# A change to a kernel

A Trainium2 kernel in raw Bass. Each change is traced through the code before it is run; then its result is given, and at the end why.

## The inputs

From the reference program:

~~~python
D_MODEL = 1024
BATCH = 1
SEQ = 512
DEPTH = 2
GRID_W = 64
CTX_LEN = 256
N_EVEN = (DEPTH + 1) // 2
N_ODD = DEPTH // 2
N_MOD = 6
ATT_WIDTH = D_MODEL // 2
HY_WIDTH = D_MODEL - ATT_WIDTH
ATT_V_DIM = 128
ATT_HEADS = ATT_WIDTH // ATT_V_DIM
ATT_QK_DIM = ATT_V_DIM // 2
Q_COLS = ATT_HEADS * 2 * ATT_QK_DIM
K_COLS = ATT_HEADS * 2 * ATT_QK_DIM
V_COLS = ATT_HEADS * ATT_V_DIM
KV_START = Q_COLS
HY_START = Q_COLS + K_COLS + V_COLS
HY_COLS = 3 * HY_WIDTH
IN_COLS = HY_START + HY_COLS
Q_BLOCK = 128
ROPE_BASE = 10000.0
HY_POS_EMB = 33
HY_FILTER_HIDDEN = 64
HY_SHORT_CONV = 3
HY_DECAY_TARGET = 1e-2
HY_FAST_DECAY_PCT = 0.3
HY_SLOW_DECAY_PCT = 1.5
HY_FILTER_STD = 0.005
POOL_WINDOWS = (2, 4, 8, 16)
POOL_GROUPS = len(POOL_WINDOWS)
POOL_GROUP_DIM = D_MODEL // POOL_GROUPS
D_FF = 4 * D_MODEL
NORM_EPS = 1e-6
SUBLN_EPS = 1e-5
LRU_WIDTH = D_MODEL
LRU_BLOCKS = 8
LRU_BLOCK_W = LRU_WIDTH // LRU_BLOCKS
CONV_W = 4
LRU_C = 8.0
MLA_HEADS = 8
QK_NOPE = 128
QK_ROPE = 64
def setup_inputs(seed=0):
    out = dict(first_inputs(seed))
    for name, value in second_inputs(seed + 1).items():
        if name != "x":
            out[name + "_2"] = value
    return out
def setup_inputs(seed=0):
    import zlib
    import numpy as np
    out = dict(_drawn_inputs(seed))
    spreads = {}
    factors = {'norm1_g': 3.292,
     'mix_b_out': 6.543,
     'lam_q1': 7.462,
     'lam_k1': 3.005,
     'lam_q2': 8.0,
     'lam_k2': 6.724,
     'subln_g': 5.003,
     'hy_conv_b': 8.0,
     'hy_pos_b1': 8.0,
     'hy_freq1': 8.0,
     'hy_pos_b2': 7.807,
     'hy_freq2': 8.0,
     'pool_scale': 4.847,
     'conv_b_2': 4.994,
     'lru_ba_2': 47.095,
     'lru_bx_2': 21.934,
     'q_norm_g_2': 8.0,
     'kv_norm_g_2': 8.0,
     'final_norm_g_2': 26.456}
    for name, (base, spread) in spreads.items():
        noise = np.random.default_rng([zlib.crc32(name.encode()), seed]).standard_normal(out[name].shape)
        drawn = base * np.exp(spread * noise) if base else spread * noise
        out[name] = jnp.asarray(drawn.astype(out[name].dtype))
    for name, factor in factors.items():
        out[name] = (out[name] * factor).astype(out[name].dtype)
    return out
~~~

## The kernel

This version passes the check below. Parts that the changes do not touch are left out, as marked.

~~~python
import math
import numpy as np
import concourse.bass as bass
from concourse import mybir
D, T, C = 1024, 512, 256
P = 128
KD = D // P
FF = 4 * D
F2 = -(-8 * D // (3 * 256)) * 256
SLOT = 2048
RING = 3
ADA_COLS = 384
# ... lines 13 to 15 left out
MODS_N = 6 * D // P
# ... lines 17 to 22 left out
POOL = (2, 4, 8, 16)
PAD = max(POOL) // 2
POOL_COLS = P - 2 * PAD
POOL_N = -(-T // POOL_COLS)
def pool_from(i):
    return min(max(POOL_COLS * i - PAD, 0), T - P)
# ... lines 29 to 67 left out
def make_stages():
    stages, slot, evac, staged, taken = [], 0, 0, 0, 0
    for i, s in enumerate(_STAGES):
        st = Stage(i, *s)
        st.slot0, st.evac0, st.staged0, st.taken0 = slot, evac, staged, taken
# ... lines 73 to 79 left out
    for (i, s), count in zip(late, (1, 1, 3, 3, 5, 5, 3, 3, 3, 2, 1)):
# ... lines 81 to 83 left out
    for n, first in enumerate((5, 9, 18)):
        section = [(st, s) for st in stages[first:first + 4] for s in range(st.slots)][1:-1]
        for i, (st, s) in enumerate(section):
            at, to = (MODS_N * j // len(section) for j in (i, i + 1))
# ... lines 88 to 91 left out
        self.index, self.st, self.g0 = index, st, st.slot0
# ... lines 93 to 96 left out
        self.sem = ctx.enter_context(nc.semaphore(name))
        self.step, self.raised, self.seen = step, 0, {}
    def next(self, me, n=1):
        self.seen[me.name] = self.seen.get(me.name, 0) + n
        return self.seen[me.name] * self.step
# ... lines 102 to 104 left out
        self.done = Signal(nc, ctx, f"{name}_done")
    def count(self, ins, sig):
        sig.raised += 1
        self.last = (sig, sig.raised)
        return ins
    def own(self):
        sig, n = self.last
        return sig.sem, n * sig.step
def build(nc, a, out):
# ... lines 114 to 118 left out
    with ctx:
        base0 = (nc.sbuf_base + 31) // 32 * 32
        total = (nc.sbuf_bytes_remaining - 64) // 4
        ctx.enter_context(nc.sbuf_tensor("slab", [P, total], f32))
        cursor = [base0]
        def place(name, shape, dt=f32, at=None):
            size = 4 * int(np.prod(shape[1:]))
            where = cursor[0] if at is None else at
            if at is None:
                cursor[0] += (size + 31) // 32 * 32
                assert cursor[0] <= base0 + 4 * total, (name, cursor[0])
            return nc.alloc_sbuf_tensor_at(name, list(shape), dt, offset=where)
        h = place("residual", [P, KD, T])
        first_at = cursor[0]
        first_home = place("first_rows", [P, CTX_ADA_N, ADA_COLS])
        xh = place("x_hi", [P, KD, T], f32r, at=first_at)
        taps_sum = place("taps_sum", [P, 4, T], at=first_at + 4 * 4 * T)
        cursor[0] = first_at + 4 * KD * T
# ... lines 137 to 142 stand in the diff
        wh_at = cursor[0]
        wh = place("w_hi", [P, RING, SLOT], f32r)
        ring_f = place("ring_f32", [P, RING, 4, T], at=wh_at)
        small_at = cursor[0]
        small = place("small", [P, 8, T])
        big_at = cursor[0]
        big = place("big", [P, 32, T])
        ada_at = cursor[0]
        ada_w = place("ada_w", [P, 2, D])
        cond_row = place("cond_row", [P, D])
        extra = place("extra", [P, 6, T], at=ada_at)
        staging = place("staging", [P, 2, T])
        rstd = place("rstd", [P, T])
        sq = place("squares", [P, 2, T])
        t1 = place("t1", [P, T])
        ones = place("ones", [P, P])
# ... lines 159 to 163 left out
        mods = place("mods", [P, 2, 48])
# ... lines 165 to 167 left out
        gain = place("gain", [P, 8])
        gainc = place("gain_ctx", [P, 8])
        decay4 = place("lru_decay", [P, 16])
        cols = place("cols", [P, 32])
# ... lines 172 to 182 left out
        lamp, eps6, eps5, lame, neglam, postg = (cols[:, 0:2], cols[:, 2:3], cols[:, 3:4], cols[:, 4:6],
# ... lines 184 to 188 left out
        ps = ctx.enter_context(nc.psum_tensor("psum", [P, 8, T], f32))
        def B(i, n=T):
            return ps[:, i, 0:n]
# ... lines 192 to 194 left out
        def S(name, step=1):
            if name not in signals:
                signals[name] = Signal(nc, ctx, name, step)
            return signals[name]
        def L(name):
            return S(name, 16)
# ... lines 201 to 203 left out
        taken, hid_hi_ready = S("taken"), S("hid_hi_ready")
        slot_done = S("slot_done")
# ... lines 206 to 220 left out
        mixed, mlp1, mlp2 = stages[0:5], stages[5:9], stages[9:13]
        apart = (0, 1, mixed[4].slot0, mixed[4].slot0 + 1)
        hybrid = [stages[13:22], stages[22:31]]
        sites = [Site(n, *x) for n, x in enumerate((
# ... lines 225 to 231 left out
        sum_added = S("sum_added")
# ... lines 233 to 274 left out
        def fill_of(n):
            return uses1[2 * n:2 * n + 2] if 2 * n < len(uses1) else (None, None)
        for n, (hd, q) in enumerate(steps1):
            for name in (*fill_of(n), ("osum", hd - 1) if hd and q == 1 else None):
                if name:
                    fill_at[name] = len(fill_at) + 1
        fill_at["osum", HEADS1 - 1] = len(fill_at) + 1
        pool_band = small[:, 0:5, :].rearrange("p a t -> p (a t)")[:, 0:len(POOL) * POOL_N * POOL_COLS]
# ... lines 283 to 288 stand in the diff
            me = engines["sync"]
            me.e = eng
            def load(dst, src, sig):
                me.count(eng.dma_start(dst, src).then_inc(L(sig).sem, 16), L(sig))
            def load_first_ada(n):
                b = n % ADA_DEEP
                if n >= ADA_DEEP:
# ... lines 296 to 298 left out
            def load_slot(st, s):
                g = st.slot0 + s
                if g >= RING:
                    eng.wait_ge(slot_done.sem, g - RING + 1)
                eng.dma_start(raw[:, g % RING, 0:st.floats], a["w%d" % st.index][s]).then_inc(w_loaded[g % RING].sem, 16)
            def load_stage(st, first=0):
                for s in range(first, st.slots):
                    load_slot(st, s)
            load(vec[:], a["vec"], "vec_loaded")
# ... lines 308 to 336 left out
            load(dft_in, a["dft_in"].rearrange("(k p) f -> p k f", p=P), "dft_loaded")
            eng.wait_ge(slot_done.sem, hy.slot0 + 6)
            load(dft_back, a["dft_back"].rearrange("k p t -> p k t"), "dft_back_loaded")
            eng.wait_ge(staging_used.sem, out1.staged0)
            for r in range(2):
                load(filter_w[64 * r:64 * r + 64], a["pos_w3"].rearrange("p (a n) -> p a n", a=2), "filter_w_loaded")
            eng.wait_ge(S("taps_used").sem, 4)
            load_slot(out1, 0)
            eng.wait_ge(S("fill_out").sem, fill_at["k", 1, 1, 1])
            load_slot(out1, 1)
            eng.wait_ge(S("conv_out").sem, 4)
            load(cond_row[:], a["c_row"], "row_loaded")
            load_stage(out1, 2)
            load_slot(mlp1[0], 0)
            load_slot(mlp1[0], 1)
            load_slot(mlp1[0], 2)
            load_slot(mlp1[0], 3)
            load(small[:, 4, :].bitcast(i32), a["pos2"], "pos2_loaded")
            load_stage(mlp1[0], 4)
            load_stage(mlp1[1])
# ... lines 357 to 367 stand in the diff
                load_stage(st, 2 if st is mlp2[0] else 0)
            for l in range(2):
                load_slot(hybrid[l][0], 0)
                load_slot(hybrid[l][0], 1)
                load_slot(hybrid[l][0], 2)
                load(small[:, 0:4, :], a["lru_w"][l].rearrange("p (a n) -> p a n", a=4), "lru_loaded")
                for st in hybrid[l][:4]:
                    load_stage(st, 3 if st is hybrid[l][0] else 0)
                load_slot(hybrid[l][4], 0)
                load_slot(hybrid[l][4], 1)
                for pair in range(HEADS2 // 2):
                    if pair:
                        eng.wait_ge(S("proj_out").sem, 9 * (4 * l + pair))
                    load(w_q, a["w_uq"][l, pair].rearrange("k p n -> p k n"), "proj_loaded")
                    load(w_k, a["w_ukv"][l, pair, :, 0:256], "proj_loaded")
                    load(w_v, a["w_ukv"][l, pair, :, 256:512], "proj_loaded")
                load_stage(hybrid[l][4], 2)
                if l == 0:
                    eng.wait_ge(S("values2").sem, HEADS2)
                    load(cond_row[:], a["c2_row"], "row_loaded")
# ... lines 388 to 392 left out
            eng.wait_ge(L("stored").sem, 16 * (KD))
# ... lines 394 to 424 left out
        def _(eng):
            me = engines["tensor"]
            me.e = eng
            mm = nc.tensor.matmul
# ... lines 429 to 470 left out
            def first_ada(n):
                eng.wait_ge(first_loaded[n % ADA_DEEP].sem, 32 * (n // ADA_DEEP + 1))
                for kk in range(KD):
                    q, at = 32 * (kk % 4), kk % 4 * ADA_COLS
# ... lines 475 to 483 left out
            def row_sums(site=None):
                eng.wait_ge(sum_added.sem, sum_added.next(me, 2 * (KD - 1) if site is merged else KD - 1))
                if site is merged:
                    mm(B(6), ones[:], t1[:], start=True, stop=False)
                    mm(B(6), eps_ones[:], first_sum, start=False, stop=True)
                    ins = mm(B(5), ones[:], first_sum, start=True, stop=True)
                else:
                    ins = mm(B(6), ones[:], t1[:], start=True, stop=True)
                me.count(ins.then_inc(S("ssq_ready").sem, 1), S("ssq_ready"))
# ... lines 493 to 516 left out
            def first_sum_of(n):
                eng.wait_ge(S("sq_summed").sem, 1 if n == T else 2)
                mm(B(6 if n == T else 7, n), ones[:], first_norms[n][0], start=True, stop=True).then_inc(S("first_summed").sem, 1)
            eng.wait_ge(S("consts_ready").sem, S("consts_ready").next(me))
            me.count(mm(ps[:, 6, 0:2], ones[0:64, :], lamp[0:64, :], start=True, stop=True).then_inc(S("lam_sums").sem, 1), S("lam_sums"))
# ... lines 522 to 543 left out
            eng.wait_ge(L("ident_loaded").sem, L("ident_loaded").next(me))
# ... lines 545 to 554 left out
            def fill_free():
                eng.wait_ge(S("fill_read").sem, S("fill_out").raised)
# ... lines 557 to 563 left out
            def filter_layer(n):
                fill_free()
                if n == 0:
                    eng.wait_ge(L("filter_loaded").sem, L("filter_loaded").next(me, 4))
# ... lines 568 to 577 left out
            def taps(t, half):
                fill_free()
                if t == 0 and half == 0:
                    eng.wait_ge(L("filter_w_loaded").sem, L("filter_w_loaded").next(me, 2))
# ... lines 582 to 584 left out
            def spectrum(of, part, f, odd):
                fill_free()
                if of == "u":
                    if (part, f, odd) == (0, 0, 0):
                        eng.wait_ge(L("dft_loaded").sem, L("dft_loaded").next(me))
# ... lines 590 to 593 left out
                at = 256 * part + f * P
# ... lines 595 to 606 left out
            def back(j):
                if j == 0:
                    eng.wait_ge(S("product_ready").sem, 2)
                    eng.wait_ge(L("dft_back_loaded").sem, L("dft_back_loaded").next(me))
                    eng.wait_ge(S("exp1").sem, 2 * len(steps1))
                    eng.wait_ge(S("turned1").sem, len(steps1))
                for odd in range(2):
                    at = slice(256 * odd, 256 * odd + 256)
# ... lines 615 to 625 left out
            for n, (hd, q) in enumerate(steps1):
# ... lines 627 to 637 left out
                for j in range(KEYS1 // P):
                    ins = nc.tensor.transpose(ps[:, 4 + j // 4, (j % 4) * P:(j % 4 + 1) * P],
                                              rows1(n)[:, j * P:(j + 1) * P], ident[:])
                me.count(ins.then_inc(S("turns1").sem, 1), S("turns1"))
                fill(fill_of(n)[1])
                if hd and q == 1:
                    osum1()
            values1(HEADS1 - 1)
            back(0)
            osum1()
            for j in range(1, 4):
# ... lines 649 to 671 stand in the diff
                    ins = mm(ps[:, 5 + n % 2, to], pool_z[:, i, n * P:(n + 1) * P], pool_band[:, g, i, 0:to.stop - to.start],
# ... lines 673 to 678 stand in the diff
                pool_window(2 * g)
                pool_window(2 * g + 1)
            mlp(mlp2)
            for l in range(2):
                products(hybrid[l][0], xh, xl)
                eng.wait_ge(L("lru_loaded").sem, L("lru_loaded").next(me))
                gates = [(st, s) for st in hybrid[l][1:4] for s in range(st.slots)]
                for n, (st, s) in enumerate(gates):
                    if n < KD:
                        t, bank = n, 4 + 2 * (n % 2)
# ... lines 689 to 691 left out
                        mm(B(bank), LRU_W[:, t, :], big[:, t, :], start=True, stop=True)
                        mm(B(bank + 1), LRU_W[:, 8 + t, :], big[:, t, :], start=True, stop=True).then_inc(S("gates_out").sem, 1)
                    if n == KD:
                        eng.wait_ge(S("latents_squared").sem, l + 1)
                        for k in range(2):
                            mm(B(4), ones[:], sq[:, k, :], start=k == 0, stop=k == 1)
                        mm(B(5), ones[:], latent2, start=True, stop=True).then_inc(S("latents_summed").sem, 1)
# ... lines 699 to 702 left out
                def proj2(pair, o):
                    if o == 0:
                        eng.wait_ge(L("proj_loaded").sem, L("proj_loaded").next(me, 3))
# ... lines 706 to 718 left out
                def scores2(i):
# ... lines 720 to 729 left out
                    mm(ps[:, 2 + n % 3, q * P:keys], ident_b, causal_b, start=False, stop=True).then_inc(S("scores2").sem, 1)
# ... lines 731 to 766 left out
        def _(eng):
# ... lines 768 to 770 left out
            def first_squares(tiles, n, at, loaded):
                for k, x in enumerate(tiles):
                    if k in loaded:
                        eng.wait_ge(L(loaded[k]).sem, 16)
                    if k >= 3 or at and k:
                        eng.wait_ge(S("sq_added").sem, at + k - 2 if k >= 3 else at)
                    act(sq[:, k % 2, 0:n] if k else first_norms[n][0], x, ACT.Square).then_inc(S("sq_ready").sem, 1)
            def first_scale(n, bank, i):
                eng.wait_ge(S("first_summed").sem, i)
                act(first_norms[n][1], B(bank, n), ACT.Sqrt, bias=eps6, scale=1.0 / D).then_inc(S("first_rooted").sem, 1)
            def row_copy(n):
                eng.wait_ge(ada_cols.sem, n + 1)
                act(first_rows[:, n, :], ps[:, n, 0:ADA_COLS], ACT.Copy).then_inc(ada_used.sem, 1)
            def norm_his(outs, tiles):
                for o, x in zip(outs, tiles):
                    eng.wait_ge(S("y_ready").sem, S("y_ready").next(me))
                    me.count(act(o, x, ACT.Copy).then_inc(S("hi_ready").sem, 1), S("hi_ready"))
                    eng.wait_ge(*me.own())
            def row_sigmoid(n):
                eng.wait_ge(L("row_loaded").sem, 16 * n)
# ... lines 791 to 797 stand in the diff
                        eng.wait_ge(sum_added.sem, before + 2 * m - 2)
                    act(sq[:, 0, :] if m else first_sum, h[:, m, :], ACT.Square)
                    act(sq[:, 1, :] if m else t1[:], h[:, m, :], ACT.Square,
                        scale=V("final_g", m)).then_inc(part_squared.sem, 1)
                else:
                    if m >= 3:
                        eng.wait_ge(sum_added.sem, before + m - 2)
# ... lines 805 to 810 stand in the diff
                eng.wait_ge(S("root_used").sem, S("root_ready").raised)
                eng.wait_ge(S("ssq_ready").sem, S("ssq_ready").next(me))
                me.count(act(rstd[:], B(6), ACT.Sqrt, bias=eps12[:] if site is merged else eps6,
                             scale=1.0 / D).then_inc(S("root_ready").sem, 1), S("root_ready"))
                if site is merged:
                    act(first_root, B(5), ACT.Sqrt, bias=eps6, scale=1.0 / D).then_inc(S("first_root").sem, 1)
            def scaled_his(site):
                root(site)
                split_hi(site.g0 + 2)
                shift = mods[:, site.buf, site.col:site.col + KD]
                for k in range(KD):
# ... lines 822 to 828 left out
                    me.count(act(xh[:, k, :], sq[:, k % 2, :], ACT.Identity, bias=shift[:, k:k + 1]).then_inc(S("hi_ready").sem, 1), S("hi_ready"))
                    eng.wait_ge(*me.own())
                eng.wait_ge(scaled.sem, 2 * site.index + 2)
            def split_hi(g):
# ... lines 833 to 835 left out
                act(wh[:, r, 0:st.floats], raw[:, r, 0:st.floats], ACT.Copy).then_inc(w_hi_ready.sem, 1)
# ... lines 837 to 853 left out
            def lru_in(s, o, r, dst):
                if s == 0:
                    return act(dst, sq[:, o, :], ACT.Identity, bias=shift_out[:, o:o + 1])
                return act(dst, B(2 * r + o), ACT.Copy)
            def angle_sine(st, s):
                if st is mlp1[1] and s in (2, 4):
                    eng.wait_ge(S("angles2").sem, S("angles2").next(me))
                    at = small[:, 5 if s == 2 else 6, :]
                    me.count(act(at, at, ACT.Sin).then_inc(S("sines2").sem, 1), S("sines2"))
            def mlp(section, site=None):
                for st in section:
                    if st is section[-1]:
                        ready_root()
                    for s in range(st.slots):
                        g, r = st.slot0 + s, (st.slot0 + s) % 2
                        split_ahead(st, s)
# ... lines 870 to 876 stand in the diff
                            for o in range(2):
                                q = st.staged0 + 2 * s + o
                                eng.wait_ge(staging_used.sem, q - 1)
                                if g in site_of:
                                    ins = act(staging[:, q % 2, :], sq[:, o, :], ACT.Relu, bias=shift_out[:, o:o + 1])
                                else:
                                    ins = act(staging[:, q % 2, :], B(2 * r + o), ACT.Relu)
# ... lines 884 to 886 left out
                        elif st.name == "gateup":
                            if g in site_of:
                                ins = act(staging[:, s % 2, :], sq[:, 0, :], ACT.Silu, bias=shift_out[:, 0:1])
# ... lines 890 to 894 left out
                            act(hid_h[:, s, :], t1[:], ACT.Copy).then_inc(hid_hi_ready.sem, 1)
            eng.wait_ge(L("vec_loaded").sem, L("vec_loaded").next(me))
# ... lines 897 to 901 left out
            me.count(act(sp[:, 0, :], sp[:, 1, :], ACT.Exp, scale=-1.0).then_inc(S("sp_exp").sem, 1), S("sp_exp"))
            eng.wait_ge(*me.own())
            eng.wait_ge(S("lam_sums").sem, S("lam_sums").next(me))
            me.count(act(lame, ps[:, 6, 0:2], ACT.Exp).then_inc(S("lam_exp").sem, 1), S("lam_exp"))
# ... lines 906 to 921 left out
            ident_f = ACT.Identity
            stage(mixed[0], lambda s, o, r, dst: act(dst, B(2 * r + o), ident_f, bias=q_bias[:, 2 * s + o:2 * s + o + 1],
                                                     scale=64 ** -0.5))
            stage(mixed[1], lambda s, o, r, dst: act(
                dst[:, 0:T if o < 2 else C], B(2 * r + o) if o < 2 else B(4 + 2 * r + o - 2, C), ident_f,
                bias=V("mix_b_in", 4 + 2 * s + o % 2)))
# ... lines 928 to 949 left out
            def oroot1(hd):
                eng.wait_ge(S("fill_out").sem, fill_at["osum", hd])
                eng.wait_ge(S("root_used").sem, S("root_ready").raised)
                me.count(act(rstd[:], B(7), ACT.Sqrt, bias=eps5, scale=1.0 / P).then_inc(S("fill_read").sem, 1), S("fill_read"))
                eng.wait_ge(S("fill_read").sem, fill_at["osum", hd])
                me.count(act(warm[:], eps5, ACT.Copy).then_inc(S("root_ready").sem, 1), S("root_ready"))
                eng.wait_ge(*me.own())
            def fill(use):
# ... lines 958 to 971 left out
                act(dst, B(7), ACT.Copy).then_inc(S("fill_read").sem, 1)
# ... lines 973 to 977 left out
            for j in range(4):
                eng.wait_ge(S("u_turns").sem, j + 1)
                act(u_cols[:, :, j * P:(j + 1) * P], B(4 + j).rearrange("p (t n) -> p t n", n=P), ACT.Copy).then_inc(S("u_turned").sem, 1)
            for n, (hd, q) in enumerate(steps1):
# ... lines 982 to 986 left out
                me.count(act(small[:, 0:6, q * P:(q + 1) * P],
                                        ps[:, 4:6, :].rearrange("p a t -> p (a t)")[:, 0:KEYS1].rearrange("p (j t) -> p j t", t=P),
                                        ACT.Copy).then_inc(S("turned1").sem, 1), S("turned1"))
# ... lines 990 to 1004 left out
            bias_out = V("mix_b_out", 0, 8)
            row_sigmoid(2)
            ready_root()
            for s in range(mixed[4].slots):
                evacuate(mixed[4], s, lambda s, o, r, dst: act(dst, B(2 * r + o), ident_f, bias=bias_out[:, 2 * s + o:2 * s + o + 1]))
                for m in (2 * s, 2 * s + 1):
                    eng.wait_ge(staging_used.sem, mixed[4].staged0 + m + 1)
# ... lines 1012 to 1034 stand in the diff
                scaled_his(sites[2 + 2 * l])
                stage(hybrid[l][0], lru_in)
                def lru_gates(t):
                    n, bank = KD * l + t, 4 + 2 * (t % 2)
                    eng.wait_ge(S("gates_out").sem, n + 1)
                    if t >= 2:
                        eng.wait_ge(S("tanh_used").sem, n - 1)
                        eng.wait_ge(S("in_gate_used").sem, n - 1)
                    if t == 1:
                        eng.wait_ge(staging_used.sem, hybrid[l][0].staged0 + KD)
                    me.count(act(tanh_of[t % 2], B(bank), ACT.Sigmoid, bias=V("ba%d" % l, t)).then_inc(me.done.sem, 1), me.done)
                    act(big[:, 29 + t % 2, :], B(bank + 1), ACT.Sigmoid, bias=V("bx%d" % l, t)).then_inc(S("gates_read").sem, 1)
                    eng.wait_ge(*me.own())
                    act(tanh_of[t % 2], tanh_of[t % 2], ACT.Tanh, scale=decay4[:, n:n + 1]).then_inc(S("tanh_ready").sem, 1)
                def lru_root(t):
                    eng.wait_ge(S("m2_ready").sem, KD * l + t + 1)
                    act(extra[:, 1 + t % 2, :], extra[:, 1 + t % 2, :], ACT.Sqrt, scale=-1.0).then_inc(S("m_ready").sem, 1)
# ... lines 1052 to 1056 left out
                def latent_roots():
                    eng.wait_ge(S("latents_summed").sem, l + 1)
                    eng.wait_ge(S("root_used").sem, S("root_ready").raised)
                    act(rstd[:], B(4), ACT.Sqrt, bias=eps6, scale=0.5 / P)
                    act(latent2, B(5), ACT.Sqrt, bias=eps6, scale=1.0 / P).then_inc(S("latent_roots").sem, 1)
# ... lines 1062 to 1079 left out
                def proj_take(pair, o):
# ... lines 1081 to 1087 left out
                    act(dst, B(count % 2, T if o < 5 else 256), ACT.Copy,
                        scale=192 ** -0.5 if o < 3 else 1.0).then_inc(S("proj_evacuated").sem, 1)
# ... lines 1090 to 1100 left out
                for i in range(steps2):
# ... lines 1102 to 1108 left out
                    act(extra[:, 0:q + 1, q * P:(q + 1) * P],
                        B(5 + n % 2, (q + 1) * P).rearrange("p (j t) -> p j t", t=P), ACT.Copy).then_inc(S("turned2").sem, 1)
# ... lines 1111 to 1122 left out
        def _(eng):
# ... lines 1124 to 1126 left out
            def inverse_root(n=T):
                eng.wait_ge(S("root_ready").sem, S("root_ready").next(me))
                me.count(v.reciprocal(rstd[:, 0:n], rstd[:, 0:n]).then_inc(me.done.sem, 1), me.done)
                eng.wait_ge(*me.own())
            def summed(tiles, n):
# ... lines 1132 to 1137 left out
                me.count(v.tensor_copy(cols[:, 10:11], cols[:, 30:31]).then_inc(S("sq_summed").sem, 1), S("sq_summed"))
            def normed(tiles, n, outs):
                r = first_norms[n][1]
                eng.wait_ge(S("first_rooted").sem, 1 if n == T else 2)
                me.count(v.reciprocal(r, r).then_inc(me.done.sem, 1), me.done)
# ... lines 1143 to 1171 left out
            def part_sum(m, site=None):
                eng.wait_ge(part_squared.sem, part_squared.next(me))
                if m and site is merged:
                    me.count(v.tensor_tensor(first_sum, first_sum, sq[:, 0, :], ALU.add).then_inc(sum_added.sem, 1), sum_added)
                    eng.wait_ge(*me.own())
                    me.count(v.tensor_tensor(t1[:], t1[:], sq[:, 1, :], ALU.add).then_inc(sum_added.sem, 1), sum_added)
                    eng.wait_ge(*me.own())
                elif m:
                    me.count(v.tensor_tensor(t1[:], t1[:], sq[:, m % 2, :], ALU.add).then_inc(sum_added.sem, 1), sum_added)
# ... lines 1181 to 1200 left out
            def scale_tiles(site):
# ... lines 1202 to 1204 left out
                me.count(v.tensor_copy(shift_out[:], ps[:, 4, 0:2]).then_inc(me.done.sem, 1), me.done)
# ... lines 1206 to 1208 left out
                for o in range(2):
                    me.count(v.tensor_tensor(sq[:, o, :], B(2 * (site.g0 % 2) + o), rstd[:], ALU.mult).then_inc(scaled.sem, 1), scaled)
                    eng.wait_ge(*me.own())
                root_free()
            def root_free():
                me.count(v.tensor_copy(cols[:, 31:32], cols[:, 30:31]).then_inc(S("root_used").sem, 1), S("root_used"))
                eng.wait_ge(*me.own())
# ... lines 1216 to 1220 left out
            def rope(dst, src, cos, sin, free=None):
                me.count(v.stream_shuffle(t1[:], src, [(j + 16) % 32 for j in range(32)]).then_inc(me.done.sem, 1), me.done)
# ... lines 1223 to 1225 left out
                me.count(v.tensor_tensor(t1[:], t1[:], sin, ALU.mult).then_inc(me.done.sem, 1), me.done)
# ... lines 1227 to 1273 left out
            def modulation(st, s):
                for layer, m, n in st.ada.get(s, []):
                    if layer >= 2 and m == 0:
                        eng.wait_ge(L("row_loaded").sem, 16 * (layer + 1))
                    at_n, loaded, nth = ada_place(n)
                    eng.wait_ge(loaded.sem, 16 * nth)
                    me.count(v.tensor_tensor_reduce(at_n, at_n, cond_row[:], 1.0, V("ada_b%d" % layer, m),
                                                    ALU.mult, ALU.add, mods[:, layer % 2, m:m + 1]).then_inc(ada_read.sem, 1), ada_read)
                    eng.wait_ge(*me.own())
            def rotary2(st, s):
                if st is mlp1[1] and s == 1:
                    eng.wait_ge(L("pos2_loaded").sem, L("pos2_loaded").next(me))
# ... lines 1286 to 1291 left out
                    me.count(reduce_angle(small[:, 5, :], sq[:, 0, :], 0.25, t1[:]).then_inc(S("angles2").sem, 1), S("angles2"))
                    eng.wait_ge(*me.own())
                if st is mlp1[1] and s == 3:
                    me.count(reduce_angle(small[:, 6, :], sq[:, 0, :], 0, t1[:]).then_inc(S("angles2").sem, 1), S("angles2"))
# ... lines 1296 to 1300 left out
            def mlp(section, gate, next_gain, site=None):
                buf, col = gate
                for st in section:
                    if st is section[-1]:
                        next_gain()
                    for s in range(st.slots):
                        g, r = st.slot0 + s, (st.slot0 + s) % 2
                        split_ahead(st, s)
                        if st.name == "up":
                            for o in range(2):
                                q, k = st.staged0 + 2 * s + o, 2 * s + o
                                eng.wait_ge(evacuated.sem, st.evac0 + 2 * s + o + 1)
                                used(v.tensor_tensor(t1[:], staging[:, q % 2, :], staging[:, q % 2, :], ALU.mult), q, wait=True)
                                eng.wait_ge(hid_hi_ready.sem, hid_hi_ready.next(me))
                                me.count(v.tensor_tensor(hid_l[:, k, :], t1[:], hid_h[:, k, :].bitcast(f32), ALU.subtract).then_inc(x_ready.sem, 1), x_ready)
                                eng.wait_ge(*me.own())
                        elif st.name == "gateup":
                            eng.wait_ge(evacuated.sem, st.evac0 + s + 1)
                            if g in site_of:
                                ins = v.scalar_tensor_tensor(t1[:], sq[:, 1, :], shift_out[:, 1:2], staging[:, s % 2, :],
                                                             ALU.add, ALU.mult)
                            else:
                                ins = v.tensor_tensor(t1[:], B(2 * r + 1), staging[:, s % 2, :], ALU.mult)
# ... lines 1324 to 1326 left out
                            me.count(v.tensor_tensor(hid_l[:, s, :], t1[:], hid_h[:, s, :].bitcast(f32), ALU.subtract).then_inc(x_ready.sem, 1), x_ready)
                            eng.wait_ge(*me.own())
                        else:
                            eng.wait_ge(slot_done.sem, g + 1)
                            me.count(v.scalar_tensor_tensor(h[:, s, :], B(2 * r), mods[:, buf, col + s:col + s + 1], h[:, s, :],
                                                            ALU.mult, ALU.add).then_inc(taken.sem, 1), taken)
                            eng.wait_ge(*me.own())
                            if st is section[-1]:
# ... lines 1335 to 1340 stand in the diff
                    for o in range(2):
                        m = 2 * s + o
                        staged(st, s, o, lambda x, q: used(
                            v.scalar_tensor_tensor(h[:, m, :], x, mods[:, buf, col + m:col + m + 1], h[:, m, :],
                                                   ALU.mult, ALU.add), q))
                    for o in range(2):
                        part_sum(2 * s + o, site)
# ... lines 1348 to 1364 left out
            def gains(dst, scale, g=None):
                if g is None:
                    me.count(v.tensor_scalar(dst, scale, 1.0, None, ALU.add).then_inc(me.done.sem, 1), me.done)
                    eng.wait_ge(*me.own())
                else:
                    me.count(v.scalar_tensor_tensor(dst, scale, 1.0, g, ALU.add, ALU.mult).then_inc(me.done.sem, 1), me.done)
# ... lines 1371 to 1373 left out
            me.count(v.memset(ones[:], 1.0).then_inc(me.done.sem, 1), me.done)
            eng.wait_ge(*me.own())
            me.count(v.memset(ps[:, 0:CTX_ADA_N, 0:ADA_COLS], 0.0).then_inc(me.done.sem, 1), me.done)
            eng.wait_ge(*me.own())
            me.count(v.memset(eps6, 1e-6).then_inc(me.done.sem, 1), me.done)
            eng.wait_ge(*me.own())
            me.count(v.memset(cols[:, 30:31], 0.0).then_inc(me.done.sem, 1), me.done)
# ... lines 1381 to 1387 left out
            eng.wait_ge(L("vec_loaded").sem, L("vec_loaded").next(me))
# ... lines 1389 to 1405 left out
            me.count(v.reciprocal(s, s).then_inc(me.done.sem, 1), me.done)
# ... lines 1407 to 1446 left out
            me.count(v.tensor_tensor(mods[:, 0, 0:3 * CTX_ADA_N], turned[:, :, 0], V("ada_b0", 0, 3 * CTX_ADA_N), ALU.add).then_inc(me.done.sem, 1), me.done)
# ... lines 1448 to 1455 left out
            eng.wait_ge(L("rope1_loaded").sem, L("rope1_loaded").next(me))
            eng.wait_ge(L("vbias_loaded").sem, L("vbias_loaded").next(me))
# ... lines 1458 to 1476 left out
            def max1(n, parts=(0, 1)):
                for c in parts:
                    at = 2 * (n % 2) + c
# ... lines 1480 to 1483 left out
            for s in range(6):
                for o in range(2):
# ... lines 1486 to 1489 left out
                    def conv(x, q):
# ... lines 1491 to 1496 left out
                        if j >= 8:
                            me.count(v.tensor_tensor(big[:, 12 + j, :], big[:, 12 + j, :], t1[:], ALU.mult).then_inc(me.done.sem, 1), me.done)
# ... lines 1499 to 1501 left out
            me.count(v.tensor_copy(cols[:, 29:30], cols[:, 30:31]).then_inc(S("proj1_ready").sem, 1), S("proj1_ready"))
            eng.wait_ge(*me.own())
            def combine1(n):
                at = 2 * (n % 2)
                eng.wait_ge(S("exp1").sem, S("exp1").next(me, 2))
                me.count(v.reciprocal(rsum[:, at:at + 2], sums[:, at:at + 2]).then_inc(me.done.sem, 1), me.done)
                eng.wait_ge(*me.own())
                me.count(v.tensor_tensor(rsum[:, at + 1:at + 2], rsum[:, at + 1:at + 2], neglam, ALU.mult).then_inc(me.done.sem, 1), me.done)
                eng.wait_ge(*me.own())
                me.count(v.tensor_scalar(rows1(n), rows1(n), rsum[:, at:at + 1], None, ALU.mult).then_inc(me.done.sem, 1), me.done)
# ... lines 1512 to 1515 left out
            def head1(hd):
                me.count(v.scalar_tensor_tensor(t1[:], B(6), postg, rstd[:], ALU.mult, ALU.mult).then_inc(S("root_used").sem, 1), S("root_used"))
                eng.wait_ge(*me.own())
                me.count(v.tensor_copy(xh[:, hd, :], t1[:]).then_inc(S("head1").sem, 1), S("head1"))
                eng.wait_ge(*me.own())
                me.count(v.tensor_tensor(xl[:, hd, :], t1[:], xh[:, hd, :].bitcast(f32), ALU.subtract).then_inc(x_ready.sem, 1), x_ready)
# ... lines 1522 to 1530 left out
            def tap_rows(t, half):
                eng.wait_ge(S("fill_out").sem, fill_at["tap", t, half])
                if t == 0 and half == 0:
                    eng.wait_ge(L("decay_loaded").sem, L("decay_loaded").next(me))
# ... lines 1535 to 1537 left out
                if half:
                    if t == 0:
                        me.count(v.memset(t1[0:1, :], 0.0).then_inc(me.done.sem, 1), me.done)
                        eng.wait_ge(*me.own())
                    me.count(v.tensor_tensor(taps_sum[:, t, :], sq[:, 1, :], t1[:], ALU.add).then_inc(me.done.sem, 1), me.done)
                    me.count(v.tensor_tensor(taps_diff[:, t, :], sq[:, 1, :], t1[:], ALU.subtract).then_inc(S("taps_used").sem, 1), S("taps_used"))
# ... lines 1544 to 1552 left out
            def product(f, mirror):
# ... lines 1554 to 1556 left out
                me.count(v.tensor_tensor(t1[:], us, ks, ALU.mult).then_inc(me.done.sem, 1), me.done)
# ... lines 1558 to 1564 left out
                me.count(v.tensor_tensor(ur, ur, t1[:], ALU.subtract).then_inc(me.done.sem, 1), me.done)
# ... lines 1566 to 1602 left out
            def long_conv(j):
                eng.wait_ge(S("conv_out").sem, S("conv_out").next(me))
                long_out = B(2 + j).rearrange("p (two i) -> p i two", two=2)
                me.count(v.scalar_tensor_tensor(in_time(t1[:]), in_time(big[:, 20 + j, :]), V("hy_bias", j), long_out, ALU.mult, ALU.add).then_inc(me.done.sem, 1), me.done)
                eng.wait_ge(*me.own())
                me.count(v.tensor_tensor(t1[:], t1[:], big[:, 16 + j, :], ALU.mult).then_inc(me.done.sem, 1), me.done)
# ... lines 1609 to 1617 left out
            gains(gain[:, :], mods[:, 0, 32:40], V("norm2_g0", 0, 8))
            row_silu(2)
            eng.wait_ge(L("ident_loaded").sem, 16)
            eng.wait_ge(L("causal_loaded").sem, 16)
# ... lines 1622 to 1624 left out
            eng.wait_ge(*me.own())
            add_out(mixed[4], (0, 16), sites[0])
            scale_tiles(sites[0])
            def pool_gains():
                eng.wait_ge(ada_read.sem, LATE_N + 16)
                gains(gain[:, :], mods[:, 1, 8:16], V("norm1_g1", 0, 8))
            mlp(mlp1, (0, 40), pool_gains)
# ... lines 1632 to 1650 stand in the diff
                eng.wait_ge(ada_read.sem, LATE_N + MODS_N + 16)
                gains(gain[:, :], mods[:, 0, 8:16], V("final_g", 0, 8))
            def last_gains():
                pass
            mlp(mlp2, (1, 40), merged_gains, merged)
            for l in range(2):
                eng.wait_ge(ada_read.sem, LATE_N + (2 + l) * MODS_N)
                scale_tiles(sites[2 + 2 * l])
                for s in range(4):
                    for o in range(2):
                        j = 2 * s + o
                        dst = big[:, j, :]
                        def conv4(x, q):
# ... lines 1664 to 1671 left out
                            me.count(v.tensor_copy(cols[:, 28:29], cols[:, 30:31]).then_inc(S("conv_ready").sem, 1), S("conv_ready"))
# ... lines 1673 to 1675 left out
                def lru_a(t):
                    eng.wait_ge(S("tanh_ready").sem, KD * l + t + 1)
                    r = tanh_of[t % 2]
                    me.count(v.tensor_scalar(t1[:], r, 1.0, None, ALU.add).then_inc(me.done.sem, 1), me.done)
                    eng.wait_ge(*me.own())
                    me.count(v.reciprocal(t1[:], t1[:]).then_inc(me.done.sem, 1), me.done)
                    eng.wait_ge(*me.own())
                    me.count(v.scalar_tensor_tensor(extra[:, 3, :], r, 2.0, t1[:], ALU.mult, ALU.mult).then_inc(S("tanh_used").sem, 1), S("tanh_used"))
# ... lines 1684 to 1709 left out
                me.count(v.reciprocal(rstd[:], rstd[:]).then_inc(me.done.sem, 1), me.done)
                eng.wait_ge(*me.own())
                for k in range(2):
                    me.count(v.scalar_tensor_tensor(big[:, 24 + k, :], big[:, 24 + k, :], V("qg%d" % l, k), rstd[:], ALU.mult, ALU.mult).then_inc(me.done.sem, 1), me.done)
                    eng.wait_ge(*me.own())
                me.count(v.reciprocal(latent2, latent2).then_inc(me.done.sem, 1), me.done)
# ... lines 1716 to 1733 left out
                def weights2(n):
                    q, c = n % 4, n % 3
                    eng.wait_ge(S("exp2").sem, n + 1)
                    me.count(v.reciprocal(rsum[:, c:c + 1], sums[:, c:c + 1]).then_inc(me.done.sem, 1), me.done)
# ... lines 1738 to 1741 left out
                def head2(hd):
                    eng.wait_ge(S("values2").sem, HEADS2 * l + hd + 1)
                    me.count(v.tensor_tensor(t1[:], B(7), big[:, 8 + hd, :], ALU.mult).then_inc(S("head2").sem, 1), S("head2"))
                    eng.wait_ge(*me.own())
                    me.count(v.tensor_tensor(t1[:], t1[:], big[:, hd, :], ALU.add).then_inc(me.done.sem, 1), me.done)
# ... lines 1747 to 1765 left out
                if l == 0:
                    eng.wait_ge(S("first_root").sem, 1)
                    me.count(v.reciprocal(first_root, first_root).then_inc(me.done.sem, 1), me.done)
# ... lines 1769 to 1839 left out
        both = np.stack([gate.reshape(D, F2 // P, P), up.reshape(D, F2 // P, P)], 2).reshape(D, 2 * F2)
# ... lines 1841 to 1881 left out
        .reshape(2, P, 384) for q in range(4)]) for n in range(2)]))
# ... lines 1883 to 1898 left out
~~~

## The check

Each version is built for the chip and then run in the instruction-level simulator with its race detector on. The run must end, and the outputs must be finite and agree with the reference within bounds. A version can fail by a data race, a semaphore race, a deadlock, NaN or inf, wrong values, a read of memory that it has not written, or a refusal by the build. The simulator fills memory that was never written with NaN and refuses most reads of bytes that still belong to an earlier tile.

## Change 1, to the kernel above

~~~diff
--- before.py
+++ after.py
@@ -137,6 +137,9 @@
         xz_at = cursor[0]
         xz = place("x_mod", [P, KD, T])
         xl = place("x_lo", [P, KD, T], f32r, at=xz_at)
+        pool_x = place("pool_x", [P, KD, T], at=first_at)
+        pool_w = place("pool_w", [P, 4, T], at=xz_at + 4 * 4 * T)
+        pool_acc = place("pool_acc", [P, 2, T], at=xz_at)
         raw_at = cursor[0]
         raw = place("w_raw", [P, RING, SLOT])
         wl = place("w_lo", [P, RING, SLOT], f32r, at=raw_at)
@@ -283,6 +286,8 @@
         pool_band = pool_band.rearrange("p (g i n) -> p g i n", g=len(POOL), i=POOL_N)
         pool_z = big[:, 16:26, :].rearrange("p a t -> p (a t)").rearrange("p (i n) -> p i n", i=POOL_N)
         pool_banks = ((0, 1, 2), (3, 4, 7))
+        pool_shift = big[:, 26:28, :].rearrange("p a t -> p (a t)")
+        pool_roots = cols[:, 16:16 + POOL_N]
         block = ctx.enter_context(nc.Block())
         @block.sync
         def _(eng):
@@ -357,11 +362,13 @@
             eng.wait_ge(S("angles2").sem, 1)
             load(small[:, 0:5, :].rearrange("p a t -> p (a t)")[:, 0:len(POOL) * POOL_N * POOL_COLS], a["pool_band"], "pool_loaded")
             load_stage(mlp1[2])
-            load_stage(mlp1[3])
+            for s in range(4):
+                load_slot(mlp1[3], s)
+            load(pool_w[:], a["pool_w"].rearrange("p (a n) -> p a n", a=4), "pool_w_loaded")
+            load_stage(mlp1[3], 4)
             load_slot(mlp2[0], 0)
             load_slot(mlp2[0], 1)
             eng.wait_ge(slot_done.sem, stages[9].slot0)
-            load(big[:, 12:16, :], a["pool_w"].rearrange("p (a n) -> p a n", a=4), "pool_loaded")
             eng.wait_ge(ada_read.sem, LATE_N + MODS_N)
             load(cond_row[:], a["c2_row"], "row_loaded")
             for st in mlp2:
@@ -649,23 +656,31 @@
                 back(j)
             products(mixed[4], xh, xl)
             mlp(mlp1)
-            row_sums()
-            eng.wait_ge(L("pool_loaded").sem, L("pool_loaded").next(me, 2))
+            eng.wait_ge(L("pool_loaded").sem, L("pool_loaded").next(me))
+            eng.wait_ge(L("pool_w_loaded").sem, L("pool_w_loaded").next(me))
+            eng.wait_ge(S("pool_accs").sem, len(POOL))
+            for j in range(2):
+                mm(B(5 + j), ones[:], pool_acc[:, j, :], start=True, stop=True).then_inc(S("pool_shift_out").sem, 1)
             def pool_mix(g):
-                eng.wait_ge(S("pool_shifted").sem, 2 * g + 2)
+                eng.wait_ge(S("pool_raw").sem, 2 * g + 2)
                 if g >= 2:
-                    eng.wait_ge(S("pool_turned").sem, 3 * (g - 1))
+                    eng.wait_ge(S("pool_turned").sem, POOL_N * (g - 1))
                 for i in range(POOL_N):
                     for k in range(2):
-                        at = (2 * g + k) * 256
                         ins = mm(ps[:, pool_banks[g % 2][i // 2], i % 2 * 256:i % 2 * 256 + 256],
-                                 big[:, 2 * g + k, pool_from(i):pool_from(i) + P], big[:, 12 + at // T, at % T:at % T + 256],
+                                 pool_x[:, 2 * g + k, pool_from(i):pool_from(i) + P], pool_w[:, g, k * 256:k * 256 + 256],
                                  start=k == 0, stop=k == 1)
                     if i % 2 == 1 or i == POOL_N - 1:
                         ins.then_inc(S("pool_mixed").sem, 1)
+            def pool_sums():
+                eng.wait_ge(sum_added.sem, sum_added.next(me, KD - 1))
+                eng.wait_ge(S("pool_shift_read").sem, 2)
+                for i in range(POOL_N):
+                    ins = mm(ps[:, 5, i:i + 1], t1[:, pool_from(i):pool_from(i) + P], ones[:, 0:1], start=True, stop=True)
+                me.count(ins.then_inc(S("ssq_ready").sem, 1), S("ssq_ready"))
             def pool_window(n):
                 g = n // 2
-                eng.wait_ge(S("pool_turned").sem, 3 * (g + 1))
+                eng.wait_ge(S("pool_turned").sem, POOL_N * (g + 1))
                 eng.wait_ge(S("pool_used").sem, max(0, n - 1))
                 for i in range(POOL_N):
                     to = pool_cols(i)
@@ -673,6 +688,7 @@
                              start=True, stop=True)
                 me.count(ins.then_inc(S("pool_out").sem, 1), S("pool_out"))
             pool_mix(0)
+            pool_sums()
             for g in range(len(POOL)):
                 if g + 1 < len(POOL):
                     pool_mix(g + 1)
@@ -791,7 +807,7 @@
                 act(ada_w[:, 0, :], cond_row[:], ACT.Sigmoid).then_inc(S("row_sigmoid").sem, 1)
             def ready_root():
                 act(warm[:], eps12[:], ACT.Sqrt)
-            def tile_part(m, site=None):
+            def tile_part(m, site=None, to_pool=False):
                 before = sum_added.seen.get("scalar", 0)
                 if site is merged:
                     if m:
@@ -805,6 +821,8 @@
                     act(sq[:, m % 2, :] if m else t1[:], h[:, m, :], ACT.Square).then_inc(part_squared.sem, 1)
                 if site:
                     act(unscaled(site)[0][:, m, :], h[:, m, :], ACT.Copy, scale=gain[:, m:m + 1]).then_inc(part_hi.sem, 1)
+                if to_pool:
+                    act(pool_x[:, m, :], h[:, m, :], ACT.Copy, scale=gain[:, m:m + 1]).then_inc(S("pool_raw").sem, 1)
                 if m == KD - 1:
                     sum_added.next(me, 2 * (KD - 1) if site is merged else KD - 1)
             def root(site=None):
@@ -870,7 +888,7 @@
                         angle_sine(st, s)
                         if st is section[-1]:
                             eng.wait_ge(taken.sem, st.taken0 + s + 1)
-                            tile_part(s, site)
+                            tile_part(s, site, section is mlp1)
                         elif st.name == "up":
                             if g not in site_of:
                                 eng.wait_ge(slot_done.sem, g + 1)
@@ -1012,23 +1030,15 @@
                     tile_part(m, sites[0])
             scaled_his(sites[0])
             mlp(mlp1)
-            root()
-            for k in range(KD):
-                eng.wait_ge(S("pool_scaled").sem, k + 1)
-                act(big[:, k, :], big[:, k, :], ident_f, bias=mods[:, 1, k:k + 1]).then_inc(S("pool_shifted").sem, 1)
-            def pool_turn(g):
-                for j, bank in enumerate(pool_banks[g % 2]):
-                    eng.wait_ge(S("pool_mixed").sem, 3 * g + j + 1)
-                    n = min(2, POOL_N - 2 * j)
-                    act(pool_z[:, 2 * j:2 * j + n, g * 256:(g + 1) * 256], B(bank, n * 256).rearrange("p (i n) -> p i n", n=256),
-                        ACT.Copy).then_inc(S("pool_turned").sem, 1)
-            pool_turn(0)
-            for g in range(len(POOL)):
-                if g + 1 < len(POOL):
-                    pool_turn(g + 1)
-                for n in (2 * g, 2 * g + 1):
-                    eng.wait_ge(S("pool_used").sem, n + 1)
-                    tile_part(n, sites[1])
+            for j in range(2):
+                eng.wait_ge(S("pool_shift_out").sem, j + 1)
+                act(big[:, 26 + j, :], B(5 + j), ACT.Copy).then_inc(S("pool_shift_read").sem, 1)
+            eng.wait_ge(S("root_used").sem, S("root_ready").raised)
+            eng.wait_ge(S("ssq_ready").sem, S("ssq_ready").next(me))
+            me.count(act(pool_roots, ps[:, 5, 0:POOL_N], ACT.Sqrt, bias=eps6, scale=1.0 / D).then_inc(S("root_ready").sem, 1), S("root_ready"))
+            for n in range(KD):
+                eng.wait_ge(S("pool_used").sem, n + 1)
+                tile_part(n, sites[1])
             scaled_his(sites[1])
             mlp(mlp2, merged)
             for l in range(2):
@@ -1335,6 +1345,16 @@
                                 part_sum(s, site)
                         rotary2(st, s)
                         modulation(st, s)
+                        if st is mlp1[3] and 3 <= s < 3 + len(POOL):
+                            pool_shifts(s - 3)
+            def pool_shifts(g):
+                eng.wait_ge(L("pool_w_loaded").sem, 16)
+                acc = pool_acc[:, g // 2, g % 2 * 256:g % 2 * 256 + 256]
+                me.count(v.tensor_scalar(acc, pool_w[:, g, 0:256], mods[:, 1, 2 * g:2 * g + 1], None, ALU.mult).then_inc(me.done.sem, 1), me.done)
+                eng.wait_ge(*me.own())
+                me.count(v.scalar_tensor_tensor(acc, pool_w[:, g, 256:512], mods[:, 1, 2 * g + 1:2 * g + 2], acc,
+                                                ALU.mult, ALU.add).then_inc(S("pool_accs").sem, 1), S("pool_accs"))
+                eng.wait_ge(*me.own())
             def add_out(st, gate, site):
                 buf, col = gate
                 for s in range(st.slots):
@@ -1632,19 +1652,30 @@
             eng.wait_ge(ada_read.sem, LATE_N + MODS_N)
             me.count(v.tensor_tensor(gainc[:], mods[:, 1, 16:24], V("pool_scale", 0, 8), ALU.mult).then_inc(me.done.sem, 1), me.done)
             eng.wait_ge(*me.own())
-            inverse_root()
-            for k in range(KD):
-                me.count(v.scalar_tensor_tensor(big[:, k, :], h[:, k, :], gain[:, k:k + 1], rstd[:], ALU.mult, ALU.mult).then_inc(S("pool_scaled").sem, 1), S("pool_scaled"))
-            eng.wait_ge(*me.own())
-            root_free()
+            eng.wait_ge(S("pool_raw").sem, KD)
             gains(gain[:, :], mods[:, 1, 32:40], V("norm2_g1", 0, 8))
+            eng.wait_ge(S("root_ready").sem, S("root_ready").next(me))
+            me.count(v.reciprocal(pool_roots, pool_roots).then_inc(me.done.sem, 1), me.done)
+            eng.wait_ge(*me.own())
+            eng.wait_ge(S("pool_shift_read").sem, 2)
+            def pool_turn(g):
+                for i in range(POOL_N):
+                    eng.wait_ge(S("pool_mixed").sem, 3 * g + i // 2 + 1)
+                    at = slice(i % 2 * 256, i % 2 * 256 + 256)
+                    me.count(v.scalar_tensor_tensor(pool_z[:, i, g * 256:(g + 1) * 256], ps[:, pool_banks[g % 2][i // 2], at],
+                                                    cols[:, 16 + i:17 + i], pool_shift[:, g * 256:(g + 1) * 256],
+                                                    ALU.mult, ALU.add).then_inc(S("pool_turned").sem, 1), S("pool_turned"))
+            pool_turn(0)
             for n in range(KD):
+                if n % 2 == 0 and n // 2 + 1 < len(POOL):
+                    pool_turn(n // 2 + 1)
                 eng.wait_ge(S("pool_out").sem, S("pool_out").next(me))
                 me.count(v.scalar_tensor_tensor(h[:, n, :], B(5 + n % 2), gainc[:, n:n + 1], h[:, n, :],
                                                              ALU.mult, ALU.add).then_inc(S("pool_used").sem, 1), S("pool_used"))
                 eng.wait_ge(*me.own())
                 if n:
                     part_sum(n - 1, sites[1])
+            root_free()
             part_sum(KD - 1, sites[1])
             scale_tiles(sites[1])
             def merged_gains():
~~~

### Trace

1. The hunks in order.
 - Allocation: `pool_x` at `first_at` (the bytes of `xh`), `pool_w` at `xz_at + 4*4*T` (`xl` tiles 4 to 7), `pool_acc` at `xz_at` (`xl` tiles 0 and 1).
 - Views: `pool_shift` = `big` 26:28, `pool_roots` = `cols` 16:21.
 - Sync: the pool weights are loaded into `pool_w` after slot 3 of `mlp1[3]`, under `pool_w_loaded`. The old load into `big` 12:16 goes.
 - Tensor: `row_sums()` goes. In come two shift matmuls (banks 5, 6), `pool_mix` on `pool_x`, and `pool_sums` (bank 5, columns 0 to 4) placed after `pool_mix(0)`.
 - Scalar: `tile_part` gains a `pool_x` write with `pool_raw`. `root()`, the shift loop and the scalar `pool_turn` go; shift copies and one small root come in.
 - Vector: `pool_shifts` runs at s = 3 to 6 of `mlp1[3]`. `pool_turn` moves here and `root_free` moves later.

2. Sizes. `POOL_COLS` is 128 - 16 = 112 and `POOL_N` is ceil(512/112) = 5. A group occupies three banks holding 2, 2 and 1 blocks of 256 columns. `pool_mixed` still rises 3 per group, and `pool_turned` now rises 5. The waits use `POOL_N * (g - 1)` and `POOL_N * (g + 1)`, which agree. The vector wait `3 * g + i // 2 + 1` gives 1,1,2,2,3 for g = 0 and 10,10,11,11,12 for g = 3. Counts agree.

3. Does the algebra hold? `pool_shifts` forms W0·shift[2g] + W1·shift[2g+1]. The `ones` matmul sums it over partitions into every partition, at bank 5 + g//2, columns 256·(g%2). `pool_shift` flattens two tiles, so g·256 reaches the same place. `pool_sums` takes `t1[:, window]` as stationary, so its output partition is the token, matching `pool_z`. After the root and the reciprocal, z = (x·gain)W/rms + shift·W. The values agree on paper.

4. Is `pool_w` loaded over live `xl`? Slot 3 waits `slot_done >= g - RING + 1`, which is `mlp1[3].slot0 + 1`. The first slot of the last stage has therefore finished, and the Trainium skill's TensorE page says matmuls start and complete in program order. The earlier stages' reads are past. `pool_acc` is written at s = 3 or later, after the `slot_done` wait on vector. The `pool_x` writes follow `taken`. This closes, given that the last stage multiplies `hid_h` and `hid_l`; its exact operand lines are left out.

5. Is `gain` ready and safe? `next_gain()` runs at the start of the last stage on vector, before any `taken` of that stage. Scalar reads `gain` after `taken`. The overwrite with norm2 gains waits `pool_raw >= KD`. Closed by `eng.wait_ge(S("pool_raw").sem, KD)`.

6. Bank 5. The shift matmul writes it, scalar reads it, and `pool_sums` waits `pool_shift_read >= 2` before writing. `pool_window(0)` writes bank 5 only after `pool_turned >= 5`. Vector raises that after `root_ready`, which scalar raises on completing its read of bank 5. Closed. `big` 26:28 is written after `pool_shift_out`, which follows the last hidden-tile matmul on TensorE. Closed as well.

7. Banks 0, 1 and 2, written by `pool_mix(0)`. Who used them last? The last stage of `mlp1` has eight slots, one per `h` tile, and vector reads `B(2 * r)` with r = (slot0 + s) % 2: bank 0 or bank 2, in `v.scalar_tensor_tensor(h[:, s, :], B(2 * r), ...)`. For s = 7 that read waits `slot_done >= g + 1`, so it starts only once TensorE has finished slot 7.
 In the old code TensorE next ran `row_sums()`, whose wait for KD - 1 = 7 more `sum_added` came after vector had taken tile 7. That wait guarded banks 0 and 2.

8. Which waits guard them now? The printed sequence after `mlp(mlp1)` on TensorE is:
 - `pool_loaded` and `pool_w_loaded`, both DMA counts.
 - `pool_accs >= 4`. `pool_shifts(s - 3)` runs for `3 <= s < 3 + len(POOL)`, so s = 3, 4, 5, 6. The fourth increment comes at the end of iteration s = 6 on vector, before the bank read of s = 7.
 - `pool_raw >= 2 * 0 + 2`. Scalar raises this after tile 1, behind `taken >= st.taken0 + 2`.
 - The matmuls of `pool_mix(0)` into `ps[:, 0, ...]`, `ps[:, 1, ...]`, `ps[:, 2, 0:256]`.
 The wait on all tiles, `sum_added.next(me, KD - 1)`, stands in `pool_sums()`, which is called after `pool_mix(0)`.

9. Run it by hand. After slot 7 `slot_done` rises; vector may start its 512-column read of bank 0 or bank 2. At that moment `pool_accs` can already be 4, `pool_raw` at least 2, and both loads complete. TensorE goes through two `ones` matmuls on banks 5 and 6, then i = 0 writes bank 0 and i = 4 writes bank 2. Neither parity helps: r = 0 meets i = 0 and 1, r = 1 meets i = 4.
 The overlap is in bytes, columns 0:256 of the same bank on all partitions, not only in the bank. The intervening matmuls give time but no order; vector's read increments `taken` and TensorE waits on nothing that follows it. The PSUM page of the Trainium skill says that a TensorE write and a VectorE access on one bank and quadrant at once is a collision, and that the hardware neither arbitrates nor stalls.

10. Could a left-out line close it? The body of TensorE's `mlp` is left out. A wait there before a slot's matmuls would normally cover earlier users of that bank, such as slot 5 for slot 7. Only a wait after the last slot that covers vector's read of it, such as one for its own `taken`, would order this. No printed line shows one, and the removed `row_sums()` is a printed wait that served the purpose.

11. Remaining places. `pool_mix(1)` uses banks 3, 4, 7 and follows `pool_sums`, so it stands behind all the sums. `pool_mix(2)` reuses 0, 1, 2 after `pool_turned >= 5`. `t1` is read in `pool_sums` and next written by `tile_part(0, sites[1])` after `pool_used >= 1`, which lies behind. The root counts balance: one `root_ready`, one `root_free`, before `scale_tiles`. No wait cycle appears: scalar's root needs `ssq_ready`, which needs the seven sums and scalar's own two copies, both earlier. Whether `cols` 16:21 or `big` 26:28 belong to someone else, `unscaled(sites[1])` included, rests on left-out lines.

12. Weighing. The arithmetic, the aliasing and the new semaphores hold in the printed lines. The fault is in step 8: the early `pool_mix(0)` lost the wait covering vector's read of slot 7's bank. The missing order exists on every schedule, although the physical overlap depends on timing, and a race detector that follows order would report it. The forecast is a data race on PSUM bank 0 or 2 between TensorE and VectorE; the reserve is an unseen wait at the end of TensorE's `mlp`.

Verdict before the run: it fails with a data race (chance of passing: 27 in 100).

### Result

The version failed with a data race.

~~~text
PsumBankConflict: PSUM bank conflict (core 0): PE WRITE(psum) and the earlier DVE READ(psum) both use PSUM bank 2, partitions 0-31, and nothing orders them: the earlier instruction is DVE instruction #779 and engine PE is only synchronized with DVE instructions through #777.
Prior Instruction I-16442 : DVE TensorScalarPtr wait:S[slot_done]>=48 out=[dt.float32@residual_49_set+3584:[[4096, 128], [1, 512]]] in=[dt.float32@psum_set+1024:[[4096, 128], [1, 512]], dt.float32@mods_77_set+47:[[96, 128], [1, 1]], dt.float32@residual_49_set+3584:[[4096, 128], [1, 512]]] op0=AluOpType.mult reverse0=False op1=AluOpType.add reverse1=False apply_transpose=False is_tensor_scalar_addr=False is_scalar_tensor_tensor=True is_tensor_tensor_scan=False negate_second_output=False  update:S[taken]++1
Current Instruction I-4220 :  PE Matmult out=[dt.float32@psum_set+1024:[[4096, 128], [1, 256]]] in=[dt.float32@pool_w_56_set:[[2048, 128], [1, 256]], dt.float32@pool_x_55_set+384:[[4096, 128], [1, 128]]] start_tensor_calc=True stop_tensor_calc=False tile_size=(128, 128) tile_position=(0, 0) 
~~~

## Trying a fix

Step 9 found this fault. The prior DVE instruction (#779, `slot_done` >= 48, residual+3584) is tile 7 taken from bank 2, psum+1024. The PE write there, with pool_x+384, is `pool_mix(0)`, i = 4, k = 0. PE has only DVE #777 behind it.

~~~diff
--- before.py
+++ after.py
@@ -688,4 +688,5 @@
                              start=True, stop=True)
                 me.count(ins.then_inc(S("pool_out").sem, 1), S("pool_out"))
+            eng.wait_ge(taken.sem, mlp1[3].taken0 + KD)
             pool_mix(0)
             pool_sums()
~~~

Vector raises `taken` on the tile 7 instruction itself, so waiting for `mlp1[3].taken0 + KD` orders all its reads of banks 0 and 2 before `pool_mix(0)`. That take needs only `slot_done` of a slot already issued, so no cycle appears. An absolute count leaves the `next` counts alone, and later raises belong to `mlp2` and the stages after it, behind TensorE. The remaining risk is a hidden second fault, such as another owner of `cols` 16:21 or `big` 26:28 in left-out lines. Chance of passing: 77 in 100.

The patched version passed the check.

The pass confirms in the simulator that the wait orders tile 7's read; the patched version was not run on a chip. It cures the fault and keeps the change. It holds back all of `pool_mix(0)`, though only i = 4 needed it, giving up that overlap. The forecast's "needs only `slot_done`" is false: vector also passes `L("pool_w_loaded")` and the `part_squared` waits first, none of which needs `pool_mix(0)`.

## Why change 1 failed

The deciding rule is on the PSUM page of the Trainium skill: two engines on one bank and quadrant need ordering, and the hardware does not stall. Before the change `row_sums()` supplied it, since its wait for all seven sums lay behind vector's last take. A chip that overlaps the two would raise `PSUM_COLLISION`, and vector would mostly read wrong data; this was not run.

The trace in hindsight. Steps 7 to 9 decided it, and they hold.

Step 9 left the parity open, and step 12 kept "PSUM bank 0 or 2". `slot_done>=48` gives g = 47, so r = 1 and bank 2. Bank 0's last such read, at s = 6, precedes the fourth `pool_accs` increment and is ordered.

The result settles step 10's doubt: no unseen TensorE wait covers the tile 7 read. The pass of the patched version also clears in the simulator step 11's doubt over `cols` 16:21 and `big` 26:28, and step 4's assumption about the operands of the last stage, both resting on left-out lines.

To carry over. When a wait is removed or moved behind matmuls it used to precede, list the PSUM banks those matmuls write and check that a remaining wait covers the last access of each bank by vector or scalar, read or write, including the final loop trip.
